# A change to a kernel

A Trainium2 kernel in raw Bass. Each change is traced through the code before it is run; then its result is given, and at the end why.

## The inputs

From the reference program:

~~~python
D_MODEL = 1024
BATCH = 1
SEQ = 256
DEPTH = 1
DEC_BATCH = 8
DEC_SEQ = 1
PAST_LEN = 2048
PAGE_SIZE = 128
POOL_WIDTH = D_MODEL // 2
POOL_GROUPS = 4
POOL_GROUP_DIM = POOL_WIDTH // POOL_GROUPS
POOL_WINDOWS = (2, 4, 8, 16)
POOL_HIST = max(POOL_WINDOWS) - 1
MLSTM_WIDTH = D_MODEL - POOL_WIDTH
MLSTM_HEADS = 4
HEAD_DIM = MLSTM_WIDTH // MLSTM_HEADS
CHUNK = 128
MIX_WIDTH = POOL_WIDTH + MLSTM_WIDTH
IN_COLS = POOL_WIDTH + 4 * MLSTM_WIDTH + 2 * MLSTM_HEADS
N_EXPERTS = 32
TOP_K = 4
D_FF = D_MODEL
SWIGLU_ALPHA = 1.702
SWIGLU_LIMIT = 7.0
MOE_BLOCK = 128
PLE_DIM = 256
DN_ALPHA = (2 * DEPTH) ** 0.25
DN_BETA = (8 * DEPTH) ** -0.25
LN_EPS = 1e-5
F32 = jnp.float32
kernel_name = 'hybrid_pool_mlstm_moe_deepnorm_step'
_drawn_inputs = setup_inputs
def setup_inputs(seed: int = 0) -> dict:
    key = jax.random.key(seed)
    ks = jax.random.split(key, 27)
    def nrm(k, shape, s):
        return s * jax.random.normal(k, shape, F32)
    H, dh = MLSTM_HEADS, HEAD_DIM
    return {
        'x_prompt': nrm(ks[0], (BATCH, SEQ, D_MODEL), 1.0),
        'x_sample': nrm(ks[1], (DEC_BATCH, DEC_SEQ, D_MODEL), 1.0),
        'state_pool': nrm(ks[2], (DEPTH, DEC_BATCH, POOL_HIST, POOL_WIDTH), 1.0),
        'state_mlstm_C': nrm(ks[3], (DEPTH, DEC_BATCH, H, dh, dh), 0.1),
        'state_mlstm_n': nrm(ks[4], (DEPTH, DEC_BATCH, H, dh), 0.1),
        'state_mlstm_m': nrm(ks[5], (DEPTH, DEC_BATCH, H), 0.5),
        'p_prompt': nrm(ks[6], (DEPTH, BATCH, SEQ, PLE_DIM), 1.0),
        'p_sample': nrm(ks[7], (DEPTH, DEC_BATCH, DEC_SEQ, PLE_DIM), 1.0),
        'w_in': nrm(ks[8], (DEPTH, D_MODEL, IN_COLS), D_MODEL ** -0.5),
        'b_i': nrm(ks[9], (DEPTH, H), 0.1),
        'b_f': jax.random.uniform(ks[10], (DEPTH, H), F32, 3.0, 6.0),
        'w_pool': nrm(ks[11], (DEPTH, POOL_GROUPS, POOL_GROUP_DIM, POOL_GROUP_DIM), POOL_GROUP_DIM ** -0.5),
        'pool_scale': 1.0 + nrm(ks[12], (DEPTH, POOL_WIDTH), 0.1),
        'mh_g': 1.0 + nrm(ks[13], (DEPTH, MLSTM_WIDTH), 0.1),
        'w_out': nrm(ks[14], (DEPTH, MIX_WIDTH, D_MODEL), DN_BETA * MIX_WIDTH ** -0.5),
        'ln1_g': 1.0 + nrm(ks[15], (DEPTH, D_MODEL), 0.1),
        'ln1_b': nrm(ks[16], (DEPTH, D_MODEL), 0.02),
        'w_router': nrm(ks[17], (DEPTH, D_MODEL, N_EXPERTS), D_MODEL ** -0.5),
        'b_router': nrm(ks[18], (DEPTH, N_EXPERTS), 0.01),
        'w_mlp1': nrm(ks[19], (DEPTH, N_EXPERTS, D_MODEL, 2 * D_FF), D_MODEL ** -0.5),
        'b_mlp1': nrm(ks[20], (DEPTH, N_EXPERTS, 2 * D_FF), 0.02),
        'w_mlp2': nrm(ks[21], (DEPTH, N_EXPERTS, D_FF, D_MODEL), DN_BETA * D_FF ** -0.5),
        'b_mlp2': nrm(ks[22], (DEPTH, N_EXPERTS, D_MODEL), 0.02),
        'ln2_g': 1.0 + nrm(ks[23], (DEPTH, D_MODEL), 0.1),
        'ln2_b': nrm(ks[24], (DEPTH, D_MODEL), 0.02),
        'w_ple': nrm(ks[25], (DEPTH, PLE_DIM, D_MODEL), DN_BETA * PLE_DIM ** -0.5),
        'w_ple_gate': nrm(ks[26], (DEPTH, D_MODEL, D_MODEL), D_MODEL ** -0.5),
    }
def setup_inputs(seed=0):
    import zlib
    import numpy as np
    out = dict(_drawn_inputs(seed))
    spreads = {}
    factors = {'b_router': 3.347, 'b_mlp1': 8.0, 'b_mlp2': 6.29, 'ln2_b': 2.974}
    for name, (base, spread) in spreads.items():
        noise = np.random.default_rng([zlib.crc32(name.encode()), seed]).standard_normal(out[name].shape)
        drawn = base * np.exp(spread * noise) if base else spread * noise
        out[name] = __import__('jax').numpy.asarray(drawn.astype(out[name].dtype))
    for name, factor in factors.items():
        out[name] = (out[name] * factor).astype(out[name].dtype)
    return out
~~~

## The kernel

This version passes the check below. Parts that the changes do not touch are left out, as marked.

~~~python
from contextlib import ExitStack
import numpy as np
import concourse.bass as bass
from concourse import mybir
F32 = mybir.dt.float32
BF16 = mybir.dt.bfloat16
I32 = mybir.dt.int32
U32 = mybir.dt.uint32
ALU = mybir.AluOpType
ACT = mybir.ActivationFunctionType
AX = mybir.AxisListType
P = 128
D = 1024
KD = D // P
# ... lines 15 to 20 left out
WIDE = HD + 1
HIST = 15
WINDOWS = (2, 4, 8, 16)
STATES = SAMPLES * HEADS
EXPERTS = 32
TOPK = 4
FF = 1024
PLE = 256
BLOCK = 64
PASSES = -(-TOK // BLOCK)
STEP = 4
TABLE = PASSES * EXPERTS + 2 * STEP
GTABLE = TABLE + 1
FAR = 16384.0
ALPHA = 2.0 ** 0.25
EPS = 1e-5
LIMIT = 7.0
SIG = 1.702
SLOTS = 16
SLOT = 2048
UNITS = 12
FIRST = 4
COLUMNS_IN = (0, 512, 1024, 1536, 2048)
T_U, T_Q, T_K, T_V, T_O = range(0, 20, 4)
TILES = 20
ORDER = (0, 2, 1)
C_ID, C_CAUSAL, C_BEFORE, C_ONES, C_SLOT = 0, 128, 256, 384, 512
C_EXP = C_SLOT + BLOCK
C_HIST = C_EXP + EXPERTS
C_CNT = C_HIST + 4 * SAMPLES
C_LIM = C_CNT + 4 * 16
C_BLK = C_LIM + 4
C_EPS = C_BLK + PASSES
C_SEL = C_EPS + 1
C_HEAD = C_SEL + TABLE
C_KIND = C_HEAD + STATES
C_PLACE = C_KIND + 2
C_END = C_PLACE + TABLE
def constants():
    t = np.zeros((P, C_END), np.float32)
    p = np.arange(P)
    t[:, C_ID:C_ID + P] = np.eye(P)
    t[:, C_CAUSAL:C_CAUSAL + P] = p[:, None] <= p[None, :]
    t[:, C_BEFORE:C_BEFORE + P] = p[:, None] < p[None, :]
    t[:, C_ONES:C_ONES + P] = 1.0
    t[:, C_SLOT:C_SLOT + BLOCK] = np.arange(BLOCK)[None, :]
    t[:, C_EXP:C_EXP + EXPERTS] = np.arange(EXPERTS)
    for g, w in enumerate(WINDOWS):
        for b in range(SAMPLES):
            t[b * HIST + HIST + 1 - w:(b + 1) * HIST, C_HIST + g * SAMPLES + b] = 1.0
        t[:, C_CNT + 16 * g:C_CNT + 16 * g + 16] = w / np.minimum(np.arange(16) + 1, w)
    t[:, C_LIM:C_LIM + 4] = BLOCK * np.arange(1, 5)
    t[:, C_BLK:C_BLK + PASSES] = -BLOCK * np.arange(PASSES)
    t[:, C_EPS] = EPS
    t[:, C_SEL:C_SEL + TABLE] = p[:, None] % EXPERTS == np.arange(TABLE)[None, :] % EXPERTS
    t[3 * EXPERTS:, C_SEL:C_SEL + TABLE] = 0.0
    t[:, C_HEAD:C_HEAD + STATES] = p[:, None] % HEADS == np.arange(STATES)[None, :] % HEADS
    t[:, C_KIND:C_KIND + 2] = p[:, None] // HEADS == np.arange(2)[None, :]
    t[:, C_PLACE:C_PLACE + TABLE] = (p % BLOCK)[:, None] + BLOCK * (np.arange(TABLE) // EXPERTS)[None, :]
    return t
def build(nc, consts, x_prompt, x_sample, state_pool, state_C, state_n, state_m, p_prompt, p_sample,
          w_in, b_i, b_f, w_pool, pool_scale, mh_g, w_out, ln1_g, ln1_b, w_router, b_router,
          w_mlp1, b_mlp1, w_mlp2, b_mlp2, ln2_g, ln2_b, w_ple, w_ple_gate,
          y_prompt, y_sample, pool_prompt, C_prompt, n_prompt, m_prompt,
          pool_sample, C_sample, n_sample, m_sample):
    with ExitStack() as ctx:
        def sb(name, shape, dt=F32):
            return ctx.enter_context(nc.sbuf_tensor(name, shape, dt))
        sems = {}
        def sem(name):
            if name not in sems:
                sems[name] = ctx.enter_context(nc.semaphore(name))
            return sems[name]
        ctx.enter_context(nc.allow_non_contiguous_dma(reason="gate columns and small states"))
        ring = sb("ring", [P, SLOTS, SLOT])
        cst = sb("cst", [P, C_END])
        xreg = sb("xreg", [P, 3 * D + 8])
        lnreg = sb("lnreg", [P, 2 * D + 8])
        proj = sb("proj", [P, TILES, TOK])
        xT = sb("xT", [P, KD, TOK])
        mixT = sb("mixT", [P, KD, TOK])
        wgate = mixT[:, :, :].rearrange("p k n -> p (k n)")[:, 0:KD * EXPERTS].rearrange("p (k n) -> p k n", k=KD)
        gate_parts = mixT[:, :, :].rearrange("p k n -> p (k n)")[:, 512:512 + TOK]
        wpool = sb("wpool", [P, 4, P])
        hist_mix = sb("hist_mix", [P, D])
        hist = hist_mix[:, 0:4 * P]
        bias_parts = sb("bias_parts", [3 * EXPERTS, 3 * FF], BF16)
        window = sb("window", [P, 2, 16 + SEQ])
        small = sb("small", [P, 160])
        srow = sb("srow", [STATES, 7, HD])
        scol = sb("scol", [P, 4, STATES])
        stat = sb("stat", [P, 64])
        bank = [ctx.enter_context(nc.psum_tensor(f"bank{b}", [P, 512], F32)) for b in range(8)]
        def wide(main, at, lo, hi):
            if hi <= 3:
                return main[:, 0:3 * WIDE].rearrange("p (h d) -> p h d", h=3)[:, lo:hi]
            return bank[3][:, at:at + WIDE].unsqueeze(1)
        V0, M0, V1 = 0, WIDE, 2 * WIDE
        I1, M1 = V0, M0
        HEAD_SETS = ((0, 3), (3, 4))
        logits_bank = {0: bank[4], 2: bank[0], 1: bank[1]}
        TURNED = {0: ((bank[6], 0), (bank[7], 0)), 2: ((bank[1], 256),), 1: ((bank[6], 0), (bank[7], 0))}
        ident = cst[:, C_ID:C_ID + P]
        ones = cst[:, C_ONES:C_ONES + P]
        eps = cst[:, C_EPS:C_EPS + 1]
        xtok = xreg[:, 0:3 * D].rearrange("p (c d) -> p c d", c=3)
        ktok = xreg[:, 0:1024].rearrange("p (c h d) -> p c h d", c=2, h=HEADS)
        vtok = xreg[:, 1024:2056].rearrange("p (c h d) -> p c h d", c=2, h=HEADS)
        decayed = xreg[:, 2056:3080].rearrange("p (c h t) -> p c h t", c=2, h=HEADS)
        hout = lnreg[:, 0:1024].rearrange("p (c h t) -> p c h t", c=2, h=HEADS)
        vweighted = lnreg[:, 1024:1540].rearrange("p (h d) -> p h d", h=HEADS)
        CT = lnreg[:, 1540:2056].rearrange("p (h d) -> p h d", h=HEADS)
        softp = lnreg[0:HEADS, 0:256]
        logf = lnreg[0:HEADS, 256:512]
        cumf = lnreg[0:HEADS, 512:768]
        runmax = lnreg[0:HEADS, 768:1024]
        rows = lnreg[0:HEADS, 1024:1024 + 7 * P].rearrange("h (q t) -> h q t", q=7)
        ROW_G, ROW_EMT, ROW_WK, ROW_SC = 0, 2, 4, 6
        maxdiag = [xreg[32 * c:32 * c + HEADS, 2056 + 512 * c:2568 + 512 * c].rearrange("p (h t) -> p h t", h=HEADS)
                   for c in range(2)]
        gates = sb("gates", [2 * HEADS, TOK])
        gcol = small[:, 0:28]
        dec_b = small[:, 28:32]
        nout = small[0:HEADS, 36:37]
        m1 = small[0:HEADS, 37:38]
        m2 = small[0:HEADS, 38:39]
        nlast = small[0:HEADS, 39:41]
        ddiag = small[0:HEADS, 41:45]
        mhg = small[:, 45:49]
        pscale = small[:, 49:53]
        gbias = small[0:2 * HEADS, 53:54]
        histsum = small[:, 94:126]
        den = small[:, 86:90]
        den2 = small[:, 90:94]
        brout = sb("brout", [1, EXPERTS])
        row_terms = cst[:, C_BEFORE:C_BEFORE + 2 * EXPERTS]
        stack4 = cst[:, C_BEFORE + 2 * EXPERTS:C_BEFORE + 3 * EXPERTS]
        before16 = sb("before16", [P, P], BF16)[:, :]
        ones16 = sb("ones16", [P, P], BF16)[:, :]
        mask = sb("mask", [P, 3, EXPERTS], BF16)[:, :, :]
        wbeta = hist_mix[:, 512:768].rearrange("p (k e) -> p k e", k=KD)
        ncol_out = sb("ncol_out", [HEADS, HD])
        s_gate = stat[0:STATES, 0:2]
        s_col = [stat[0:STATES, 2 + i:3 + i] for i in range(14)]
        (S_M0, S_LF, S_INTER, S_M, S_NM, S_DW, S_SC, S_EMT, S_QK, S_NQ, S_DEN, S_R, S_T, S_RSTD) = range(14)
        s_bn = stat[0:STATES, 16:22]
        s_mv = stat[0:STATES, 22:24]
        h_bn = sb("h_bn", [P, HEADS, 6])
        h_mv = stat[:, 30:38].rearrange("p (h m) -> p h m", h=HEADS)
        h_rstd = stat[:, 38:42]
        ln_bn = stat[:, 42:54]
        row_bn = [ln_bn, h_bn[:, 0:2, :].rearrange("p h s -> p (h s)"), h_bn[:, 2:4, :].rearrange("p h s -> p (h s)")]
        row_mv = [stat[:, 30 + 2 * c:32 + 2 * c] for c in range(3)]
        row_rstd = [stat[:, 38 + c:39 + c] for c in range(3)]
        ln2_cols = small[:, 126:142].rearrange("p (s k) -> p s k", s=2)
        ln1_cols = small[:, 142:158].rearrange("p (s k) -> p s k", s=2)
        ln1_shift = [stat[:, 58 + c:59 + c] for c in range(3)]
        sdiag = scol[0:STATES, 3, :]
        scq = sb("scq", [P, STATES])[:, :]
        ln1_rows_of_pairs = sb("ln1_rows_of_pairs", [P, 2, KD])[:, :, :]
        s_spread = small[0:2 * HEADS, 54:86]
        ukeep = sb("ukeep", [P, 4, HIST + SAMPLES])
        urow = sb("urow", [HIST + SAMPLES, 4 * P])
        SMALL_OUTS = 8
        Cfin = window[:, :, :].rearrange("p a t -> p (a t)")[:, 0:512].rearrange("p (h d) -> p h d", h=HEADS)
        mix2 = hist_mix[0:SAMPLES, :]
# ... lines 187 to 227 left out
        mix_flat = mixT[:, :, :].rearrange("p k n -> p (k n)")
# ... lines 229 to 241 left out
        wrout = sb("wrout", [P, KD, EXPERTS])
        x1T = xT
        total = xT[:, :, :].rearrange("p k n -> p (k n)")[:, 0:2 * D].rearrange("p (c d) -> p c d", c=2)
        x2T = ring[:, 13:15, :].rearrange("p s f -> p (s f)")[:, 0:KD * TOK].rearrange("p (k n) -> p k n", k=KD)
# ... lines 246 to 275 left out
        before = [2 if s < 4 else 1 if s < 10 else 0 for s in range(SLOTS)]
        @block.sync
        def _(sp):
# ... lines 279 to 282 left out
            def load_columns(half):
                sp.dma_start(ring[:, half, :].rearrange("p (k n) -> p k n", k=KD),
# ... lines 285 to 296 left out
            sp.wait_ge(sem("pool_chain"), 1)
            sp.dma_start(wgate[:, :, 0:2 * HEADS], w_in[0, :, 2560:2568].rearrange("(k p) n -> p k n", p=P))\
              .then_inc(sem("gate_in"), 16)
            sp.dma_start(gbias[0:HEADS, :], b_i.rearrange("o h -> h o")).then_inc(sem("gate_in"), 16)
            sp.dma_start(gbias[HEADS:2 * HEADS, :], b_f.rearrange("o h -> h o")).then_inc(sem("gate_in"), 16)
# ... lines 302 to 336 left out
            sp.wait_ge(sem("srow_ready"), 2)
            sp.dma_start(k_row, srow[:, SK, :]).then_inc(sem("qk_row"), 16)
            sp.wait_ge(sem("qk_row"), 32)
            sp.wait_ge(sem("bias_cast"), 3)
            sp.dma_start(kb, k_row.partition_broadcast(P)).then_inc(sem("kb_in"), 16)
            def load_pair(e, j, u):
                s = slot_of(UNITS * j + u)
                sp.dma_start(pair_place(s), pair_weights(e, u)).then_inc(sem(f"slot{s}"), 16)
            def load_next(n):
                load_pair(n // UNITS, n // UNITS, n % UNITS)
            for n in (0, 2):
                sp.wait_ge(sem("tile_ps"), 4 * (slot_of(n) // 2) + 4)
                load_next(n)
            sp.wait_ge(sem("scq_ready"), 1)
            load_next(8)
            sp.wait_ge(sem("mem_ps"), 2)
            for c in range(2):
                sp.dma_start(xtok[:, c, :], x_prompt[0, c * P:(c + 1) * P, :]).then_inc(sem("x_again"), 16)
            sp.dma_start(xtok[0:SAMPLES, 2, :], x_sample[:, 0, :]).then_inc(sem("x_again"), 16)
            sp.wait_ge(sem("tile_ps"), 20)
            load_next(4)
            sp.wait_ge(sem("wsum_ps"), 1)
            sp.dma_start(early_p[:, 0, :], p_prompt[0, 0, P:2 * P, :]).then_inc(sem("p_in"), 16)
            sp.dma_start(early_p[0:SAMPLES, 1, :], p_sample[0, :, 0, :]).then_inc(sem("p_in"), 16)
            sp.wait_ge(sem("Cnew_done"), 1)
            load_next(10)
            sp.wait_ge(sem("hT_ps"), 2)
            sp.dma_start(lnreg[:, 0:D], ln1_g.partition_broadcast(P).rearrange("p o d -> p (o d)"))\
              .then_inc(sem("ln1_in"), 16)
            sp.wait_ge(sem("shT_done"), 1)
            sp.dma_start(early_wple, w_ple[0].rearrange("(k p) n -> p k n", p=P)).then_inc(sem("ple_in"), 16)
            sp.wait_ge(sem("C_out"), 16)
            load_next(6)
            sp.wait_ge(sem("mix_ps"), 5)
            for n in range(12, SLOTS, 2):
                load_next(n)
            for n in range(SLOTS, UNITS * STEP, 2):
                sp.wait_ge(sem("units_used"), n - SLOTS + 2)
                load_next(n)
            def load_body(e, done):
                for n in range(0, UNITS * STEP, 2):
                    sp.wait_ge(sem("units_used"), done + (n - SLOTS + 2))
                    load_pair(e + n // UNITS, n // UNITS, n % UNITS)
            bodies = EXPERTS // STEP
            with sp.Fori(1, bodies) as i:
                load_body(i * STEP, i * (STEP * UNITS))
            sp.wait_ge(sem("passes_ready"), 1)
            npass = sp.value_load(extra[0:1, 0:1], min_val=0, max_val=PASSES - 1) + 1
            with sp.If(npass > 1):
                with sp.Fori(1, npass) as b:
                    with sp.Fori(0, bodies) as i:
                        load_body(i * STEP, b * (EXPERTS * UNITS) + i * (STEP * UNITS))
            sp.nop()
            used = npass * (EXPERTS * UNITS)
            def wait_slot(s):
                sp.wait_ge(sem("units_used"), used + ((s - FIRST) % SLOTS + 1 - SLOTS))
            wait_slot(5)
            sp.dma_start(ring[:, 5, 0:PLE], p_prompt[0, 0, 0:P, :]).then_inc(sem("p_in"), 16)
            sp.dma_start(ring[:, 4, :].rearrange("p (k n) -> p k n", k=2),
                         w_ple[0].rearrange("(k p) n -> p k n", p=P)).then_inc(sem("ple_in"), 16)
            wait_slot(7)
            for i in range(4):
                if 6 + i == 8:
                    wait_slot(9)
                sp.dma_start(ring[:, 6 + i, :].rearrange("p (k n) -> p k n", k=2),
                             w_ple_gate[0, 256 * i:256 * i + 256, :].rearrange("(k p) n -> p k n", p=P))\
                  .then_inc(sem(f"pgate_in{i}"), 16)
            for i, src in enumerate((ln2_g, ln2_b)):
                sp.dma_start(lnreg[:, D * i:D * i + D], src.partition_broadcast(P).rearrange("p o d -> p (o d)"))\
                  .then_inc(sem("ln2_in"), 16)
            for half in range(2):
                sp.wait_ge(sem("y_done"), half + 1)
                sp.dma_start(y_prompt[0, 0:P, PIECES[0][half]], final(0, P)[:, PIECES[0][half]]).then_inc(sem("y_out"), 16)
            sp.wait_ge(sem("y_done"), 3)
            sp.dma_start(y_sample[:, 0, :], final(2, SAMPLES)).then_inc(sem("y_out"), 16)
            for i, s in enumerate(PIECES[1]):
                sp.wait_ge(sem("y_done"), 4 + i)
                sp.dma_start(y_prompt[0, P:2 * P, s], final(1, P)[:, s]).then_inc(sem("y_out"), 16)
            sp.wait_ge(sem("y_out"), 96)
            sp.wait_ge(sem("C_out"), 16)
# ... lines 417 to 422 stand in the diff
                n = CHUNKS[c][1]
                if half == 0:
                    pe.wait_ge(sem(f"x_in{c}"), 16)
                for k in range(4):
                    last = pe.transpose(bank[g][:, k * P:k * P + n],
                                        xtok[0:n, c, (4 * half + k) * P:(4 * half + k + 1) * P], ident[0:n, 0:n])
                last.then_inc(sem("xT_ps"), 1)
            pe.wait_ge(sem("xT_done"), 6)
            def project(t):
                b, j = t // 4, t % 4
                if t >= 2:
                    name, count = tile_done(t - 2)
                    pe.wait_ge(sem(name), count)
                for k in range(KD):
                    if b == 0:
                        if j % 2 == 0 and k == 0:
                            pe.wait_ge(sem(f"slot{j // 2}"), 16)
                        w = ring[:, j // 2, :].rearrange("p (k n) -> p k n", k=KD)[:, k, (j % 2) * P:(j % 2 + 1) * P]
                    else:
                        s = 2 * b + k // 4
                        if j == 0 and k % 4 == 0:
                            pe.wait_ge(sem(f"slot{s}"), 16)
                        w = ring[:, s, :].rearrange("p (k n) -> p k n", k=4)[:, k % 4, j * P:(j + 1) * P]
                    last = pe.matmul(bank[t % 2][:, 0:TOK], w, xT[:, k, :], start=(k == 0), stop=(k == KD - 1))
                last.then_inc(sem("tile_ps"), 1)
            def turn_tokens(dst, first_tile, c):
                for h in range(HEADS):
                    last = pe.transpose(dst[:, h * P:(h + 1) * P], proj[:, first_tile + h, c * P:(c + 1) * P], ident)
                return last
            def pool_mix(g):
                pe.wait_ge(sem("z_ready"), g + 1)
                if g == 0:
                    pe.wait_ge(sem("pool_in"), 48)
                else:
                    pe.wait_ge(sem("pool_done"), g)
                pe.matmul(bank[7][:, 0:TOK], wpool[:, g, :], proj[:, T_U + g, :], start=True, stop=True)\
                  .then_inc(sem("pool_ps"), 1)
            def values(c, dst, at):
                for h in range(HEADS):
                    last = pe.matmul(wide(dst, at, *HEAD_SETS[h // 3])[:, h % 3, :], decayed[:, c, h, :], vtok[:, c, h, :],
                                     start=True, stop=True)
                return last
            def memory(c, dst, at):
                for h in range(HEADS):
                    last = pe.matmul(wide(dst, at, *HEAD_SETS[h // 3])[:, h % 3, :], ktok[:, c, h, :], vweighted[:, h, :],
                                     start=True, stop=True)
                return last
            def turn_heads(c):
                pe.wait_ge(sem("hn_ready"), c + 1)
                if c:
                    pe.wait_ge(sem("hT_done"), c)
                for h in range(HEADS):
                    last = pe.transpose(bank[6][:, h * P:(h + 1) * P], hout[:, c, h, :], ident)
                last.then_inc(sem("hT_ps"), 1)
            project(0)
            project(1)
            pe.wait_ge(sem("gate_in"), 48)
            for k in range(KD):
                q = k % 4
                last = pe.matmul(bank[6][32 * q:32 * q + EXPERTS, 0:TOK], wgate[:, k, :], xT[:, k, :],
                                 start=(k < 4), stop=(k >= 4))
            last.then_inc(sem("gates_ps"), 1)
            project(2)
            pe.wait_ge(sem("gates_done"), 1)
            pe.wait_ge(sem("spread_ready"), 1)
            pe.matmul(bank[6][0:2 * HEADS, 0:TOK], stack4[:, 0:2 * HEADS], gate_parts, start=True, stop=True)\
              .then_inc(sem("gates_ps"), 1)
            project(3)
            pe.wait_ge(sem("gates_done"), 2)
            pe.wait_ge(sem("spread_ready"), 2)
            pe.matmul(bank[5][0:HEADS, 0:SEQ], ident[0:2 * HEADS, HEADS:2 * HEADS], gates[:, 0:SEQ],
                      start=True, stop=True)
            pe.matmul(bank[5][0:STATES, SEQ:SEQ + 2], s_spread, cst[0:2 * HEADS, C_KIND:C_KIND + 2],
                      start=True, stop=True).then_inc(sem("gates_ps"), 1)
            pe.wait_ge(sem("hist_in"), 16)
            for g in range(4):
                last = pe.matmul(bank[7][:, g * SAMPLES:(g + 1) * SAMPLES], hist[0:SAMPLES * HIST, g * P:(g + 1) * P],
                                 cst[0:SAMPLES * HIST, C_HIST + g * SAMPLES:C_HIST + (g + 1) * SAMPLES],
                                 start=True, stop=True)
            last.then_inc(sem("hist_ps"), 1)
# ... lines 503 to 582 left out
            def mix(c, banks, ks, halves=(0, 1)):
                t0, n = CHUNKS[c]
                for half in halves:
                    for k in ks:
                        w = ring[:, k // 2, :].rearrange("p (k n) -> p k n", k=2)
                        last = pe.matmul(banks[half][0:n, :], mixT[:, k, t0:t0 + n],
                                         w[:, k % 2, half * 512:half * 512 + 512], start=(k == 0), stop=(k == KD - 1))
                    if ks[-1] == KD - 1:
                        last.then_inc(sem("mix_ps"), 1)
            def turn_rows(c, half, ready):
# ... lines 593 to 595 left out
                for k in range(4 if c < 2 else KD):
# ... lines 597 to 601 left out
            def router(c, done):
                t0, n = CHUNKS[c]
                pe.wait_ge(sem("x1T_done"), done)
                for k in range(KD):
# ... lines 606 to 628 left out
            mix(0, first, range(4, KD))
# ... lines 630 to 646 left out
            for k in range(KD):
                w = ring[:, k // 2, :].rearrange("p (k n) -> p k n", k=2)
                for q in range(4):
                    last = pe.matmul(bank[3][32 * q:32 * q + SAMPLES, 0:256], mixT[:, k, SEQ:TOK],
                                     w[:, k % 2, 256 * q:256 * q + 256], start=(k == 0), stop=(k == KD - 1))
# ... lines 652 to 655 left out
            mix(1, second, range(4, KD), (0,))
# ... lines 657 to 663 left out
            mix(1, second, range(6, KD), (1,))
# ... lines 665 to 698 left out
            def gather(n):
                for c, (_, m) in enumerate(CHUNKS):
# ... lines 701 to 730 left out
            def expert(n, j):
# ... lines 732 to 739 left out
                for k in range(KD):
# ... lines 741 to 746 left out
                    for q in range(2):
                        for t in range(2):
                            col = FF * t + 512 * q
                            last = pe.matmul(bank[q][BLOCK * t:BLOCK * (t + 1), :], xgT[:, k % 4, k // 4, :],
                                             ring[:, s, col:col + 512], start=False, stop=(k == KD - 1))
                        if k == KD - 1 and q == 0:
# ... lines 753 to 843 left out
            def gate_piece(c, i, before):
                t0, n = CHUNKS[c]
                for k in range(KD):
# ... lines 847 to 850 left out
                    last = pe.matmul(GATE_BANKS[c][i], x2T[:, k, t0:t0 + n], gate_weights(k)[:, PIECES[c][i]],
                                     start=(k == 0), stop=(k == KD - 1))
# ... lines 853 to 864 left out
            for k in range(KD):
                pe.wait_ge(sem("x2T_done"), 16 + k + 1)
                for q in range(4):
                    last = pe.matmul(GATE_BANKS[2][0][32 * q:32 * q + SAMPLES, :], x2T[:, k, SEQ:TOK],
                                     gate_weights(k)[:, 256 * q:256 * q + 256], start=(k == 0), stop=(k == KD - 1))
# ... lines 870 to 875 left out
        def _(dve):
            counts = {}
            def step(ins, name="dve_chain"):
                counts[name] = counts.get(name, 0) + 1
                ins.then_inc(sem(name), 1)
                dve.wait_ge(sem(name), counts[name])
# ... lines 882 to 1048 left out
            def mix_heads(c):
                dve.wait_ge(sem("hT_ps"), c + 1)
                dve.wait_ge(sem("tile_act"), 12)
                for h in range(HEADS):
                    ins = STT(mixT[:, 4 + h, c * P:(c + 1) * P], bank[6][:, h * P:(h + 1) * P], mhg[:, h:h + 1],
# ... lines 1054 to 1093 left out
            for h in range(HEADS):
                ins = STT(mixT[:, 4 + h, SEQ:TOK],
# ... lines 1096 to 1327 left out
        def _(act):
# ... lines 1329 to 1348 left out
            act.wait_ge(sem("gate_in"), 48)
# ... lines 1350 to 1390 left out
            def pool_group(g):
# ... lines 1392 to 1394 left out
                act.activation(mixT[:, g, :], bank[7][:, 0:TOK], ACT.Copy, scale=pscale[:, g:g + 1])\
# ... lines 1396 to 1436 left out
            def turned_rows(c, half, count):
                t0, n = CHUNKS[c]
                b, at = TURNED[c][half]
                ks, width = (4, P) if c < 2 else (KD, n)
# ... lines 1441 to 1490 left out
                    act.activation(sig[:, q, :], glu[:, q, :], ACT.Sigmoid, scale=SIG).then_inc(sem("sig_ready"), 1)
                act.wait_ge(sem("gathered"), n + 2)
                act.copy(hist_mix[:, 0:512], bank[2][:, :]).then_inc(sem("xg_copied"), 1)
                act.wait_ge(sem("aT_ps"), n + 1)
                act.copy(aT, bank[3][:, :].rearrange("p (m s) -> p m s", m=4)).then_inc(sem("aT_done"), 1)
                act.wait_ge(sem("units_used"), n * UNITS + UNITS)
                act.copy(eout, bank[4][:, :]).then_inc(sem("out_done"), 1)
            act.wait_ge(sem("gathered"), 1)
            act.copy(hist_mix[:, 0:512], bank[2][:, :]).then_inc(sem("xg_copied"), 1)
            embedded_early(1)
            act.wait_ge(sem("ple_done"), 3)
            act.nop().then_inc(sem("out_done"), 1)
            act.wait_ge(sem("gates_table"), 2)
            for q in range(1, 4):
                act.copy(gate_table[32 * q:32 * q + SAMPLES, 2, :], gate_table[0:SAMPLES, 2, :])\
                   .then_inc(sem("sample_moved"), 1)
            act.wait_ge(sem("sample_begun"), 1)
            for q in range(4):
                act.copy(sample_sum[32 * q:32 * q + SAMPLES, :].rearrange("b (h j) -> b h j", h=2),
                         sample_row.rearrange("b (h q j) -> b q h j", h=2, q=4)[:, q])\
                   .then_inc(sem("sample_moved"), 1)
            act.wait_ge(sem("passes_ready"), 1)
            npass = act.value_load(extra[0:1, 0:1], min_val=0, max_val=PASSES - 1) + 1
            with act.Fori(0, npass * EXPERTS, STEP) as n:
                for j in range(STEP):
                    expert(n + j, j)
            pT = ring[:, 5, 768:768 + 2 * P].rearrange("p (k n) -> p k n", k=2)
            act.wait_ge(sem("pT_ps"), 2)
            act.copy(pT, P_BANK.rearrange("p (k t) -> p k t", k=2)).then_inc(sem("pT_done"), 1)
            warm = stat[:, 57:58]
            act.activation(warm, eps, ACT.Sqrt)
            def last_root(i, c):
                n = CHUNKS[c][1]
                act.wait_ge(sem("row_mv"), i + 4)
                root(row_rstd[c][0:n, :], row_mv[c][0:n, 1:2], "row_rstd")
            def turned_x2(i, c, ks):
                t0, n = CHUNKS[c]
                for k in ks:
                    if k % 4 == 0:
                        act.wait_ge(sem("x2T_ps"), 2 * i + k // 4 + 1)
                    act.activation(x2T[:, k, t0:t0 + n], (bank[7], bank[4])[k // 4][:, (k % 4) * P:(k % 4) * P + n],
                                   ACT.Identity, bias=ln2_cols[:, 1, k:k + 1], scale=ln2_cols[:, 0, k:k + 1])\
                       .then_inc(sem("x2T_done"), 1)
            def embedded():
                for half in range(2):
                    act.wait_ge(sem("ple_ps"), 4 + half)
                    act.copy(ring[:, 0, 512 * half:512 * half + 512], EMBED_BANKS[0][half][:, :]).then_inc(sem("ple_done"), 1)
            def opened(c, i, count):
                act.wait_ge(sem("gate_ps"), count)
                act.activation(gate_out(c)[:, PIECES[c][i]], GATE_BANKS[c][i], ACT.Sigmoid).then_inc(sem("sig_done"), 1)
            last_root(0, 0)
            act.wait_ge(sem("ln2_cols_in"), 32)
            turned_x2(0, 0, range(4))
            last_root(1, 1)
            turned_x2(0, 0, range(4, KD))
            embedded()
            act.wait_ge(sem("comb_read"), npass * (3 * EXPERTS) + 3)
            for q in range(4):
                act.copy(sample_row.rearrange("b (h q j) -> b q h j", h=2, q=4)[:, q],
                         sample_sum[32 * q:32 * q + SAMPLES, :].rearrange("b (h j) -> b h j", h=2))\
                   .then_inc(sem("sample_moved"), 1)
            last_root(2, 2)
            turned_x2(1, 1, range(KD))
            opened(0, 0, 1)
            opened(0, 1, 2)
            turned_x2(2, 2, range(KD))
            for q in range(4):
                act.copy(ring[0:SAMPLES, 2, 256 * q:256 * q + 256], embedded_samples[32 * q:32 * q + SAMPLES, :])\
                   .then_inc(sem("ple_done"), 1)
            act.wait_ge(sem("gate_ps"), 3)
            for q in range(4):
                act.activation(gate_out(2)[0:SAMPLES, 256 * q:256 * q + 256],
                               GATE_BANKS[2][0][32 * q:32 * q + SAMPLES, :], ACT.Sigmoid).then_inc(sem("sig_done"), 1)
            for i in range(3):
                opened(1, i, 4 + i)
        @block.gpsimd
        def _(pool):
            chain = [0]
            def step(ins):
                chain[0] += 1
                ins.then_inc(sem("pool_chain"), 1)
                pool.wait_ge(sem("pool_chain"), chain[0])
            step(pool.memset(wgate, 0.0))
            step(pool.memset(window[:, :, 0:16], 0.0))
            pool.wait_ge(sem("cst_in"), 16)
            for g, w in enumerate(WINDOWS):
                u = proj[:, T_U + g, :]
                name, count = tile_done(T_U + g)
                pool.wait_ge(sem(name), count)
                step(pool.tensor_copy(window[:, 0, 16:], u[:, 0:SEQ]))
                src, shift = 0, 1
                while shift < w:
                    step(pool.tensor_tensor(window[:, 1 - src, 16:], window[:, src, 16:],
                                            window[:, src, 16 - shift:16 + SEQ - shift], ALU.add))
                    src, shift = 1 - src, 2 * shift
                first = window[:, src, 16:32]
                step(pool.tensor_tensor(first, first, cst[:, C_CNT + 16 * g:C_CNT + 16 * g + 16], ALU.mult))
                if g == 0:
                    pool.wait_ge(sem("hist_done"), 1)
                hs = histsum[:, g * SAMPLES:(g + 1) * SAMPLES]
                step(pool.tensor_tensor(hs, hs, u[:, SEQ:TOK], ALU.add))
                step(pool.tensor_scalar(hs, hs, 1.0 / w, None, ALU.mult))
                step(pool.tensor_scalar(window[:, src, 16:], window[:, src, 16:], 1.0 / w, None, ALU.mult))
                step(pool.tensor_copy(ukeep[:, g, 0:HIST], u[:, SEQ - HIST:SEQ]))
                step(pool.tensor_copy(ukeep[:, g, HIST:HIST + SAMPLES], u[:, SEQ:TOK]))
                step(pool.tensor_tensor(u[:, SEQ:TOK], hs, u[:, SEQ:TOK], ALU.subtract))
                step(pool.tensor_tensor(u[:, 0:SEQ], window[:, src, 16:], u[:, 0:SEQ], ALU.subtract))
                pool.engine_nop().then_inc(sem("z_ready"), 1)
            def by_states(out_, in0, in1, op):
                for g in range(0, STATES, 4):
                    chain[0] += 1
                    pool.tensor_tensor(out_[:, g:g + 4, :], in0[:, g:g + 4, :], in1[:, g:g + 4, :], op)\
                        .then_inc(sem("pool_chain"), 1)
                pool.wait_ge(sem("pool_chain"), chain[0])
            pool.wait_ge(sem("cq_in"), 32)
            by_states(qb, qb, Cst, ALU.mult)
            pool.engine_nop().then_inc(sem("scq_parts"), 1)
            pool.wait_ge(sem("wrout_in"), 96)
            pool.wait_ge(sem("hist_done"), 1)
            step(pool.tensor_tensor(wbeta, wrout[:, :, :],
                                    ln1_cols[:, 1, :].unsqueeze(2).to_broadcast([P, KD, EXPERTS]), ALU.mult))
            step(pool.tensor_tensor(wrout[:, :, :], wrout[:, :, :],
                                    ln1_cols[:, 0, :].unsqueeze(2).to_broadcast([P, KD, EXPERTS]), ALU.mult))
            pool.engine_nop().then_inc(sem("wr_ready"), 1)
            pool.wait_ge(sem("sbc_done"), 1)
            by_states(Cst, Cst, scol[:, 0, :].unsqueeze(2).to_broadcast([P, STATES, HD]), ALU.mult)
            pool.wait_ge(sem("sbc_done"), 2)
            pool.wait_ge(sem("kb_in"), 16)
            by_states(kb, kb, scol[:, 1, :].unsqueeze(2).to_broadcast([P, STATES, HD]), ALU.mult)
            by_states(Cst, Cst, kb, ALU.add)
            pool.engine_nop().then_inc(sem("Cnew_done"), 1)
            pool.dma_start(C_sample[0].rearrange("b h v k -> v (b h) k"), Cst).then_inc(sem("C_out"), 16)
            pool.wait_ge(sem("cfin_done"), 3)
            pool.dma_start(pool_sample[0, :, HIST - 1, :], urow[HIST:HIST + SAMPLES, :]).then_inc(sem("small_out"), 16)
            pool.dma_start(C_prompt[0, 0].rearrange("h v k -> v h k"), Cfin).then_inc(sem("small_out"), 16)
            pool.dma_start(n_prompt[0, 0], ncol_out[:, :]).then_inc(sem("small_out"), 16)
            pool.dma_start(m_prompt[0].rearrange("b h -> h b"), m2).then_inc(sem("small_out"), 16)
            pool.wait_ge(sem("sn_ready"), 1)
            pool.dma_start(n_sample[0].rearrange("b h k -> (b h) k"), srow[:, SN, :]).then_inc(sem("small_out"), 16)
            pool.dma_start(m_sample.rearrange("o b h -> (b h) o"), s_col[S_M]).then_inc(sem("small_out"), 16)
            pool.dma_start(pool_sample[0, :, 0:HIST - 1, :], state_pool[0, :, 1:HIST, :]).then_inc(sem("small_out"), 16)
            pool.dma_start(pool_prompt[0, 0], urow[0:HIST, :]).then_inc(sem("small_out"), 16)
            step(pool.memset(gate_table, 0.0))
            step(pool.memset(gate_table[:, :, 0:1], ALPHA))
            pool.engine_nop().then_inc(sem("gates_table"), 1)
            for i, c in enumerate(ORDER):
                n = CHUNKS[c][1]
                table = gate_table[0:n, c, 1:1 + PASSES * EXPERTS].rearrange("p (b e) -> p b e", b=PASSES)
                pool.wait_ge(sem("gate4_ready"), i + 1)
                step(pool.tensor_scalar(table, weight[0:n, c, :].unsqueeze(1).to_broadcast([n, PASSES, EXPERTS]),
                                        gate_sum[0:n, c, 1:2], None, ALU.mult))
            pool.engine_nop().then_inc(sem("gates_table"), 1)
            pool.wait_ge(sem("total_ready"), 2)
            for i, src in enumerate((ln2_g, ln2_b)):
                pool.dma_start(ln2_cols[:, i, :], src[0].rearrange("(k p) -> p k", p=P)).then_inc(sem("ln2_cols_in"), 16)
INPUTS = ["x_prompt", "x_sample", "state_pool", "state_mlstm_C", "state_mlstm_n", "state_mlstm_m", "p_prompt",
          "p_sample", "w_in", "b_i", "b_f", "w_pool", "pool_scale", "mh_g", "w_out", "ln1_g", "ln1_b", "w_router",
          "b_router", "w_mlp1", "b_mlp1", "w_mlp2", "b_mlp2", "ln2_g", "ln2_b", "w_ple", "w_ple_gate"]
OUTPUTS = [(1, SEQ, D), (SAMPLES, 1, D), (1, 1, HIST, 4 * P), (1, 1, HEADS, HD, HD), (1, 1, HEADS, HD), (1, 1, HEADS),
           (1, SAMPLES, HIST, 4 * P), (1, SAMPLES, HEADS, HD, HD), (1, SAMPLES, HEADS, HD), (1, SAMPLES, HEADS)]
def kernel(**inputs):
    import concourse.bacc as bacc
    from concourse.bass_utils import run_bass_kernel_spmd
    nc = bacc.Bacc("TRN2", target_bir_lowering=False, num_devices=1, dynamic_dma_scratch_size=8192)
    arrays = {"in_consts": constants()}
    for name in INPUTS:
# ... lines 1657 to 1663 left out
~~~

## The check

Each version is built for the chip and then run in the instruction-level simulator with its race detector on. The run must end, and the outputs must be finite and agree with the reference within bounds. A version can fail by a data race, a semaphore race, a deadlock, NaN or inf, wrong values, a read of memory that it has not written, or a refusal by the build. The simulator fills memory that was never written with NaN and refuses most reads of bytes that still belong to an earlier tile. The race detector takes semaphore waits and drains, with what follows from them, as order. Queue order serves between TensorE's matmuls and transposes, except in the row-tile case below; on another engine it does not order a compute instruction's write after an earlier compute instruction's read, whatever the distance. It also counts as data races, when nothing orders them, two engines on one PSUM bank and 32-partition quadrant, reads included; two matmuls from different row tiles of one tiling mode into one bank and quadrant; and two Pool instructions in which different Q7 cores both read or both write the same 16 partitions, the cores being counted from each operand's start partition. A wait on an engine's compute instruction covers its earlier compute instructions. Most reads of SBUF or PSUM bytes last written under another tensor's name are refused, padding included.

## Change 1, to the kernel above

~~~diff
--- before.py
+++ after.py
@@ -417,6 +417,10 @@
             sp.wait_ge(sem("small_out"), 16 * SMALL_OUTS)
         @block.tensor
         def _(pe):
+            pe.wait_ge(sem("pool_chain"), 1)
+            for _ in range(4):
+                pe.matmul(bank[7][0:EXPERTS, 0:KD * EXPERTS], wgate[:, 0, :], wgate.rearrange("p k n -> p (k n)"),
+                          start=True, stop=True)
             pe.wait_ge(sem("ident_in"), 16)
             for g in range(6):
                 c, half = g // 2, g % 2
~~~

### Trace

1. Single hunk, at the head of the tensor queue. It adds a wait `pool_chain >= 1`. It then adds four matmuls with stationary `wgate[:, 0, :]` and moving `wgate.rearrange("p k n -> p (k n)")`, written to `bank[7][0:EXPERTS, 0:KD * EXPERTS]`, each with start and stop set. No increment is added and no other queue changes.

2. Shapes. `wgate` is the first KD*EXPERTS = 8*32 = 256 floats of each row of `mixT`, viewed as [128, 8, 32]. The stationary operand is [128, 32] and the moving operand is [128, 256], since k steps 32 and n steps 1 and so merge into one run. The output is 32 partitions by 256 fp32, or 1024 bytes, inside one 2 KiB bank. Both inputs are fp32 in SBUF and the output is fp32 in PSUM. Nothing here is illegal for TensorE.

3. Are the operand bytes written before the first read? The Pool queue begins with `step(pool.memset(wgate, 0.0))`, and `step` attaches `pool_chain` to that memset. It is the first counted step, so value 1 means exactly that all 256 columns are zero. `wgate` is a view of `mixT`, so the tensor name also matches. The read is of written memory, and the products are finite.

4. Can the wait on `pool_chain` be met by a different increment? All `pool_chain` increments shown come from the Pool queue in sequence, each but the `by_states` ones followed by its own wait. Value 1 comes from the memset alone. SP already waits for the same value. No deadlock arises either: the memset has nothing in front of it on Pool.

5. Bank 7. The four matmuls overwrite the same 32x256 region, full K = 128, one row tile, same engine, so queue order serves. The following transposes go to `bank[g]` for g = 0 to 5. The next printed PE use of bank 7 is the history sum into columns 0 to 31, followed by `hist_ps`. Each matmul of that sum has `start=True`, so leftovers there are not accumulated. `pool_mix(0)` later writes 0 to TOK with `start=True` as well. Printed readers of bank 7 come after PE increments that follow the warm matmuls. No bank conflict shows.

6. Who else writes `wgate` near this point? SP has `sp.wait_ge(sem("pool_chain"), 1)` and then `sp.dma_start(wgate[:, :, 0:2 * HEADS], w_in[0, :, 2560:2568]...)` with `gate_in`. This DMA writes columns 0 to 7 of each of the eight 32-column groups, that is floats 0-7, 32-39, ..., 224-231 of each partition. The added moving operand reads 0 to 255, which includes all of them, and the stationary operand reads 0 to 31, which includes 0-7.

7. Is that DMA ordered against the added reads? DMA before reads could come from PE waiting for `gate_in`, or for something that follows from such a wait. Its first such wait is `pe.wait_ge(sem("gate_in"), 48)`, after `project(0)` and `project(1)`, far below the new matmuls. Reads before DMA would need SP to wait on a PE increment made at or after the new matmuls, or on something that follows from a wait on one. The only wait printed directly in front of the DMA is the Pool one, and the matmuls carry no increment. The first PE increment afterwards is `xT_ps`, and no printed SP line before the DMA waits for it.

8. Both queues are therefore released by the same event, `pool_chain` = 1. The four matmuls read at the same time as the gate columns may land. For the first matmul, the memset is ordered, but the DMA is concurrent; the same holds for the second, third and fourth. SP lines 279-282 and 285-296 are left out. A wait there on a PE result would close the gap, and nothing printed shows one.

9. Would it change values? Whatever the matmuls read, zeros or weights, the result is discarded in bank 7. The later gate matmuls wait for `gate_in` 48 and read complete weights. The harm is only the unordered pair of accesses, which the race detector counts regardless of the product being unused.

10. Weighing: wait, shapes, initialization, bank 7 and the semaphore all close. What remains is the read of `wgate` by PE against the SP DMA into columns 0 to 7 of each group, with no wait either way on the printed lines. The forecast is a data race on SBUF, reported early in the run, with an unseen SP wait as the only way out.

Verdict before the run: it fails with a data race (chance of passing: 8 in 100).

### Result

The version failed with a data race.

~~~text
RaceCondition: Single-core race (core 0)
WRITE(mixT) without proper synchronization with prior op READ(mixT) which is PE instruction #4, but this WRITE is only synchronized with PE instructions through #0. The current op is SDMA packets on HWDGE queue of SP (qSPDynamicHW) engines 0,1,2,3,4,5,6,7,8,9,10,11,12,13,14,15 (#6 on engine 0).
Prior Instruction I-646 :  PE Matmult out=[dt.float32@bank7_set:[[512, 32], [1, 256]]] in=[dt.float32@mixT_set:[[2112, 128], [1, 256]], dt.float32@mixT_set:[[2112, 128], [1, 32]]] start_tensor_calc=True stop_tensor_calc=True tile_size=(128, 32) tile_position=(0, 0) 
Current Instruction I-59 :  SP DMACopy wait:S[pool_chain]>=1 out=[dt.float32@mixT_set:[[2112, 128], [32, 8], [1, 8]]] in=[dt.float32@in_w_in_set+2560:[[2568, 128], [328704, 8], [1, 8]]] queue=qSPDynamicHW mode=Copy oob_is_err=True cce_op=AluOpType.bypass single_packet=False ant_dge_precooked=True  update:S[gate_in]+=16
~~~

## Trying a fix

Step 7 found it: the message pairs the gate DMA I-59 (SDMA #6 on engine 0), writing `mixT`, with matmul I-646 (PE #4); the write is synchronized only through PE #0. SP needs a wait on the last warm matmul, which keeps its operands and early place.

~~~diff
--- before.py
+++ after.py
@@ -296,4 +296,5 @@
             load_columns(1)
             sp.wait_ge(sem("pool_chain"), 1)
+            sp.wait_ge(sem("wgate_read"), 1)
             sp.dma_start(wgate[:, :, 0:2 * HEADS], w_in[0, :, 2560:2568].rearrange("(k p) n -> p k n", p=P))\
               .then_inc(sem("gate_in"), 16)
@@ -420,6 +421,7 @@
             pe.wait_ge(sem("pool_chain"), 1)
             for _ in range(4):
-                pe.matmul(bank[7][0:EXPERTS, 0:KD * EXPERTS], wgate[:, 0, :], wgate.rearrange("p k n -> p (k n)"),
-                          start=True, stop=True)
+                last = pe.matmul(bank[7][0:EXPERTS, 0:KD * EXPERTS], wgate[:, 0, :], wgate.rearrange("p k n -> p (k n)"),
+                                 start=True, stop=True)
+            last.then_inc(sem("wgate_read"), 1)
             pe.wait_ge(sem("ident_in"), 16)
             for g in range(6):
~~~

The wait on the fourth matmul covers the three before it, so the gate DMA follows every added read. PE reaches the increment after the memset alone, so no cycle with SP forms. The patch needs one more semaphore from the 256 on the core, of which some are reserved, and the use is not fully printed. An early access to bank 7 in left-out lines could still show, but the printed readers all follow later PE increments. Chance of passing: 90 in 100.

The patched version passed the check.

The run confirms that SP's wait on `wgate_read` orders the gate DMA after all four added matmuls, and that no further fault shows in the check; the patched version was not run on a chip. The patch cures the fault and keeps the matmuls whole. It gives up the overlap of those reads with the gate DMA, and everything behind that wait on SP's queue now follows them too. Each edit needs the other.

## Why change 1 failed

The rule comes from the message and from the check: a write needs synchronization with a prior read on another queue, even where the result of the read is thrown away. Two queues released by one count are not ordered by it.

The passing kernel before the change had no early PE reader of `wgate`: its gate matmuls stand behind `pe.wait_ge(sem("gate_in"), 48)`.

On a chip (not run) the printed code shows no harm. The added products are never used, the later printed bank 7 matmuls start with `start=True`, the DMA's data does not depend on the reads, and the real gate matmuls wait for `gate_in`. Only the checker objects.

The trace in hindsight. The forecast was right. Steps 6 and 7 decided it, and both hold. Step 7 rested partly on left-out SP lines, as step 8 says. The message settles that doubt, since no hidden SP wait covered the matmuls. Step 9's view that the values would not suffer agrees with the printed code but was not run. The closings on the `pool_chain` count and on the memset before the read hold as well, and the patched version passed with both unchanged.

To carry over. When an early filler instruction borrows an existing buffer, list every write of those bytes on another queue, a DMA's above all, and check that each is ordered either before the new read or after it, even if the result is thrown away. A queue released by the same semaphore value as the reader is the first to look at.
